# A change to a kernel

A Trainium2 kernel in raw Bass. Each change is traced through the code before it is run; then its result is given, and at the end why.

## The inputs

From the reference program:

~~~python
D_MODEL = 1024
BATCH = 1
SEQ = 512
DEPTH = 2
D_MIX = 1024
M_HEADS = 4
M_HEAD_DIM = 96
M_WIDTH = M_HEADS * M_HEAD_DIM
M_CHUNK = 128
CONV_WIDTH = 4
A_HEADS = 6
A_NOPE = 64
A_ROPE = 32
A_QK_DIM = A_NOPE + A_ROPE
A_V_DIM = 64
A_WIDTH = A_HEADS * A_V_DIM
A_Q_RANK = 256
A_KV_RANK = 128
ROPE_THETA = 10000.0
Q_BLOCK = 128
C_GROUPS = 4
C_GROUP_DIM = 64
C_WIDTH = C_GROUPS * C_GROUP_DIM
C_CHUNK = 128
IN_SIZES = (M_WIDTH, M_WIDTH, M_WIDTH, M_WIDTH, M_HEADS, M_HEADS,
            A_Q_RANK, A_KV_RANK, A_ROPE, C_WIDTH, C_WIDTH)
D_IN = 4 * M_WIDTH + 2 * M_HEADS + A_Q_RANK + A_KV_RANK + A_ROPE + 2 * C_WIDTH
N_GROUPS = 4
EXPERTS_PER_GROUP = 8
N_EXPERTS = N_GROUPS * EXPERTS_PER_GROUP
TOP_K = 2
D_EXPERT = 256
MOE_BLOCK = 256
EPS = 1e-6
D_MIX_2 = D_MODEL
DN_HEADS = 4
DN_DK = 128
DN_DV = 128
DN_CONV = 4
DN_CHUNK = 64
DN_WIDTH = DN_HEADS * DN_DV
DN_KEY_WIDTH = DN_HEADS * DN_DK
GLA_HEADS = 4
GLA_DK = 64
GLA_DV = 128
GLA_GATE_RANK = 16
GLA_TAU = 16.0
def setup_inputs(seed=0):
    out = dict(first_inputs(seed))
    for name, value in second_inputs(seed + 1).items():
        if name != "x":
            out[name + "_2"] = value
    return out
def setup_inputs(seed=0):
    import zlib
    import numpy as np
    out = dict(_drawn_inputs(seed))
    spreads = {}
    factors = {'m_conv_b': 3.524,
     'a_q_norm': 3.674,
     'a_q_head_norm': 4.794,
     'a_k_head_norm': 3.794,
     'c_v_norm': 7.804,
     'mix_out_norm': 2.816,
     'b_group': 8.0,
     'b_expert': 4.661,
     'gla_gate_b_2': 5.212,
     'dn_norm_g_2': 8.0,
     'gla_norm_g_2': 8.0}
    for name, (base, spread) in spreads.items():
        noise = np.random.default_rng([zlib.crc32(name.encode()), seed]).standard_normal(out[name].shape)
        drawn = base * np.exp(spread * noise) if base else spread * noise
        out[name] = jnp.asarray(drawn.astype(out[name].dtype))
    for name, factor in factors.items():
        out[name] = (out[name] * factor).astype(out[name].dtype)
    return out
~~~

## The kernel

This version passes the check below. Parts that the changes do not touch are left out, as marked.

~~~python
from collections import namedtuple
from contextlib import ExitStack
import numpy as np
import concourse.bass as bass
from concourse import mybir
ALU = mybir.AluOpType
ACT = mybir.ActivationFunctionType
AX = mybir.AxisListType
F32 = mybir.dt.float32
I32 = mybir.dt.int32
P = 128
S, D, L = 512, 1024, 2
T = S // P
KD = D // P
# ... lines 15 to 18 left out
AH, NOPE, ROPE, AQ, AV = 6, 64, 32, 96, 64
# ... lines 20 to 47 left out
WROW = KD * 2 * FE + 2 * D
# ... lines 49 to 64 left out
    user, slot, before = [-1] * NSLOT, {}, {}
# ... lines 66 to 137 left out
    c[:, CN["partner"]] = 4 * S
    c[NFULL:NFULL + NTIED, CN["partner"]] = np.arange(NTIED)
    tok = np.arange(T)[None, :] * P + i
    for k in range(2):
        c[:, CN["tokv"] + k * T:CN["tokv"] + (k + 1) * T] = 2 * tok - NOWHERE
        c[:, CN["tokv"] + (2 + k) * T:CN["tokv"] + (3 + k) * T] = 2 * (2 * tok + k) - NOWHERE
    c[:, CN["half"]:CN["half"] + 1] = NOWHERE + i // CAP
    for n in range(LEVELS):
        b = 1 << n
        m = ((i // (2 * b)) == (j // (2 * b))) & ((i // b) % 2 == 1) & ((j // b) % 2 == 0)
        c[:, CN["lvl"] + n * P:CN["lvl"] + (n + 1) * P] = m
        if n == 0:
            c[:, CN["lvlt"]:CN["lvlt"] + P] = m.T
        else:
            c[:, CN["lvl"] + n * P:CN["lvl"] + (n + 1) * P] = m | m.T
    return c
def counted(use):
    place = {u: n for n, u in enumerate(use)}
    assert len(place) == len(use)
    return place, [len(range(b, len(use), 8)) for b in range(8)]
def order_one():
    pair = lambda stage, i: [(stage, 2 * i), (stage, 2 * i + 1)]
    four = lambda stage, i: [(stage, 4 * i + n) for n in range(4)]
    up = lambda i: pair("uq", i) + pair("kv", i)
    scores = lambda h: [("sel", h)] + four("ms", h)
    def attend(u):
        return [("sc", u)] * (u < UNITS) + [("pT", u - 1)] * (1 <= u <= UNITS) + [("av", u - 2)] * (u >= 2)
    use = pair("xT", 0) + [("A", 0)] + pair("xT", 1) + [("A", 1)] + pair("xT", 2) + [("A", 2)] + pair("xT", 3) + [("A", 3)]
    use += [("Q", 0), ("grow", 0), ("grow", 1), ("Q", 1)] + [("cT", i) for i in range(T)] + [("Q", 2)]
    use += up(0) + up(1) + [("Q", 3), ("gcol", 0)] + four("hT", 0) + up(2) + [("Q", 4)] + four("hT", 1) + up(3)
    use += [("Q", 5)] + attend(0) + [("mv", 0)] + attend(1) + [("mv", 1)] + four("hT", 2)
    use += attend(2) + [("mv", 2)] + attend(3) + [("mv", 3)] + attend(4) + [("mo", 0)] + four("hT", 3)
    use += attend(5) + [("mo", 1)] + attend(6) + [("mo", 2)] + attend(7) + [("mo", 3)] + attend(8) + scores(0)
    use += [("wsT", 0)] + attend(9) + scores(1) + [("mout", 0)] + attend(10) + scores(2) + [("mout", 1)]
    use += attend(11) + [("c", 0)] + attend(12) + scores(3) + [("mout", 2)] + attend(13) + [("c", 1), ("mout", 3)]
    use += attend(14) + [("c", 2), ("csg", 0)] + attend(15) + [("csg", 1), ("c", 3)] + attend(16) + attend(17)
    use += pair("yT", 0) + attend(18) + [("wo", 0), ("csg", 2), ("wo", 1)] + pair("yT", 1) + [("csg", 3), ("wo", 2)]
    use += pair("yT", 2) + [("wo", 3)] + pair("fT", 0) + [("wo", 4), ("route", 0)] + pair("yT", 3) + [("wo", 5)]
    use += pair("fT", 1) + [("wo", 6), ("route", 1), ("places", 0), ("wo", 7)] + pair("fT", 2)
    use += [("places", 1), ("route", 2)] + pair("fT", 3) + [("route", 3), ("places", 2), ("table", 0), ("places", 3)]
    use += [("late", 0)]
    return counted(use)
PLAN1, BANK1 = order_one()
def order_two():
    use = [u for i in range(T) for u in (("xT", 2 * i), ("xT", 2 * i + 1), ("N0", i))]
    use += [("N1", 0), ("grT", 0), ("N1", 1), ("gl", 0), ("gl", 1), ("N1", 2), ("N1", 3)]
    use += [("T", 0), ("T", 1), ("T", 2), ("gc", 0), ("T", 3), ("T", 4), ("T", 5), ("kd", 0), ("kd", 1)]
    use += [("T", 6), ("T", 7), ("T", 8), ("ga", 0), ("ga", 1)]
    for t in range(T):
        use += [("T", 9 + t), ("go", t)] + ([("gs", t), ("ga", 2 * t + 2), ("ga", 2 * t + 3)] if t < T - 1 else [])
    use += [("vn", t) for t in range(T)] + [("kn", 0), ("kn", 1), ("T", 13), ("kt", 0), ("kt", 1), ("kn", 2), ("kn", 3)]
    use += [("gb", 0), ("gb", 1), ("T", 14), ("kt", 2), ("kt", 3), ("kk", 0), ("kk", 1), ("T", 15), ("lt", 0), ("lt", 1)]
    use += [("N2", 0), ("N2", 1), ("qsum", 0), ("qk", 0), ("qk", 1), ("N2", 2), ("gb", 2), ("gb", 3), ("N2", 3)]
    use += [("kk", 2), ("kk", 3), ("N3", 0), ("lt", 2), ("qk", 2), ("N3", 1), ("lt", 3), ("qk", 3), ("N3", 2), ("N3", 3)]
    use += [("t1", 0)]
    for s in range(1, T * (LEVELS - 1)):
        use += [("t1", s), ("up", s - 1)] + [("yg", s // 4)] * (s % 4 == 2 and s < 16)
    use += [("V", 0), ("wT", 0), ("up", T * (LEVELS - 1) - 1), ("o", 0), ("sk", 0), ("wT", 1), ("wT", 2)]
    use += [("wo", 0), ("V", 1), ("wo", 1), ("o", 1), ("sk", 1), ("yd", 0), ("V", 2), ("o", 2), ("sk", 2), ("yd", 1)]
    use += [("wo", 2), ("wo", 3), ("V", 3), ("o", 3), ("yd", 2), ("wo", 4), ("wo", 5), ("yd", 3), ("wo", 6), ("wo", 7)]
    return counted(use)
PLAN2, BANK2 = order_two()
PER2 = {
    "w_in2": 16, "w_in0": 80, "w_in1": 64, "lnp": 16, "beta_tanh": 1, "tanh": 24, "g_e": 1, "gg_e": 1, "g_ln": 1,
    "gg_ln": 1, "e_last": 1, "e_own": 1, "e_start": 1, "conv0": 12, "g_exp": 1, "ss_go": 4, "ss_k": 4, "eg": 4,
    "decay": 4, "sq": 4, "mixed": 20, "ss_o": 4, "ln_sq": 4, "pad": 1, "gu": 4, "rs_go": 4, "rs_k": 4, "dn_low": 4,
    "dt_up": 4, "kdec": 4, "kb": 4, "qt": 4, "y_att": 4, "rs_o": 4, "ln_rs": 4, "g_abs": 1, "silu": 24, "gg_abs": 1,
    "gcum_in": 1, "x_own": 1, "x_last": 1, "x_cross": 1, "gcol": 1, "kd": 1, "gla_in": 1, "gm": 1, "conv": 12,
    "gstate": 3, "ny_gla": 4, "d_arg": 4, "masked": 4, "inv0": 4, "inv": 24, "invT": 24, "state": 3, "y_rec": 4,
# ... lines 207 to 214 stand in the diff
    "qka": 4, "a_max": 17, "u_tile": 4, "ss_y": 12, "ms_y": 12, "m_e_used": 16, "masked": 16, "m_z": 4,
    "gelu_arg": 4, "gelu": 4, "ms_v": 4, "c_z": 4, "fn": 4, "choices": 4, "ranks": 4, "rows": 4, "late": 1,
    "r_shift": 1, "y_added": 4, "prm": 0,
}
Programs = namedtuple("Programs", "sync tensor scalar gpsimd vector finish")
class Signals:
    def __init__(self, nc, ctx, sems, per, base):
        self.nc, self.ctx, self.sems, self.per, self.base = nc, ctx, sems, per, base
        self.counted = {}
    def sem(self, name):
        if name not in self.sems:
            self.sems[name] = self.ctx.enter_context(self.nc.semaphore(name))
        return self.sems[name]
    def did(self, name, n=1):
        self.counted[name] = self.counted.get(name, 0) + n
        return self.sem(name), n
    def after(self, layer, name, n):
        return self.sem(name), self.base.get(name, 0) + layer * self.per.get(name, 0) + n
class Banks:
    def __init__(self, psum, sg, plan, per, base):
        self.psum, self.sg, self.plan, self.per, self.base = psum, sg, plan, per, base
    def turn(self, layer, stage, i):
        n = self.plan[stage, i]
        return n % 8, self.base[n % 8] + layer * self.per[n % 8] + n // 8
    def filled(self, layer, stage, i=0):
        b, before = self.turn(layer, stage, i)
        return self.sg.sem(f"bank_full{b}"), before + 1
    def emptied(self, layer, stage, i=0):
        b, before = self.turn(layer, stage, i)
        return self.sg.sem(f"bank_free{b}"), before + 1
    def vacant(self, layer, stage, i=0):
        b, before = self.turn(layer, stage, i)
        return self.sg.sem(f"bank_free{b}"), before
    def writer(self, layer, stage, i=0):
        b, _ = self.turn(layer, stage, i)
        return self.psum[b], (self.sg.sem(f"bank_full{b}"), 1)
    def reader(self, layer, stage, i=0):
        b, _ = self.turn(layer, stage, i)
        return self.psum[b], (self.sg.sem(f"bank_free{b}"), 1)
def block_one(nc, room, A, shared, sg, banks, steps):
    x, cn, ones, half = shared
    with ExitStack():
        def sb(name, shape, dt=F32):
            return room.enter_context(nc.sbuf_tensor("b1_" + name, shape, dt))
        arena = sb("arena", [P, NSLOT * WROW])
        nat = sb("nat", [P, T, D])
        cd = sb("cd", [P, CN["lvl"] - 4 * P])
        prms = sb("prm", [P, L, PCN])
        prbs = sb("prb", [P, L, PBN])
        def piece(at, size, **dims):
            names = list(dims)
            return arena[:, at:at + size].rearrange(f"p ({' '.join(names)}) -> p {' '.join(names)}", **dims), at + size
        natA, at = piece(0, T * NA, t=T, n=NA)
        qkc, at = piece(at, 6 * S, c=6, s=S)
        last, at = piece(at, 2 * S, c=2, s=S)
        work, at = piece(at, 2 * MWORK, a=2, n=MWORK)
        qkT, at = piece(at, 2 * AH * S, c=2, h=AH, s=S)
        qka, at = piece(at, 2 * 2 * AH * AQ, b=2, c=2, h=AH, d=AQ)
        ring2, at = piece(at, KD * 512, n=KD * 512)
        cvn, at = piece(at, T * CW, t=T, n=CW)
        prob, at = piece(at, 2 * S, b=2, s=S)
        probT, at = piece(at, 2 * S, b=2, s=S)
        lead, at = piece(at, S, s=S)
        assert at <= 4 * WROW
        ring0, at = piece(4 * WROW, KD * 512, n=KD * 512)
        ring1, at = piece(at, KD * 512, n=KD * 512)
        actT, at = piece(at, KD * S, k=KD, s=S)
        ring = [ring0, ring1, ring2]
        qT, kT = qkT[0:AQ, 0], qkT[0:AQ, 1]
# ... lines 284 to 294 left out
        q_last, k_last = last[0:MD, 0], last[0:MD, 1]
# ... lines 296 to 317 left out
        trig = sb("trig", [P, 2, T, ROPE // 2])
# ... lines 319 to 323 left out
        gates = sb("gates", [P, 2, T])
# ... lines 325 to 331 left out
        y_rows = nc.dram_tensor("y_rows", (4 * S, 512), F32, kind="Internal").ap()
# ... lines 333 to 354 left out
        yb = arena[:, 0:4 * 2 * D].rearrange("p (q d) -> p q d", q=4)
# ... lines 356 to 365 left out
        did, after = sg.did, sg.after
# ... lines 367 to 380 left out
        def run_sync(sp, ahead):
            def x_in(i):
                sp.dma_start(x[:, i, :], A["x"][tok(i), :]).then_inc(sg.sem(f"y_in{i}"), 16)
            x_in(0)
            sp.dma_start(cn[:, :], A["consts"][:, 0:4 * P]).then_inc(sg.sem("y_in0"), 16)
            x_in(1)
            sp.dma_start(prms[:, :, :], A["pc"].rearrange("l p n -> p l n")).then_inc(*did("prm", 16))
            sp.dma_start(ring[0][:, 0:KD * NA], A["w_a"][0]).then_inc(*did("w_in0", 16))
            x_in(2)
            x_in(3)
            sp.dma_start(cd[:, :], A["consts"][:, 4 * P:CN["lvl"]]).then_inc(*did("const", 16))
            sp.dma_start(posi[:, :], A["positions"]).then_inc(*did("const", 16))
            sp.dma_start(prbs[:, :, :], A["pb"].rearrange("l p n -> p l n")).then_inc(*did("const", 16))
            for l in range(L):
# ... lines 395 to 399 left out
                sp.dma_start(w_uq[:, :, :], A["w_uq"][l].rearrange("(k p) n -> p k n", p=P)).then_inc(*did("w_small", 16))
                sp.dma_start(w_ukv[:, :], A["w_ukv"][l]).then_inc(*did("w_small", 16))
                sp.dma_start(w_s[:, :, :], A["c_w_s"][l].rearrange("g t s -> t g s")).then_inc(*did("w_small", 16))
                sp.dma_start(w_r[:, :, :], A["w_r"][l].rearrange("(k p) n -> p k n", p=P)).then_inc(*did("w_small", 16))
                sp.wait_ge(*filled(l, "A", 3))
                load(0, A["w_384"][l, 2], MW)
                def last_head(c, half):
                    sp.wait_ge(*after(l, "silu", c + 1))
                    sp.dma_start(last[32 * (c % 3):32 * (c % 3) + 32, half, :], qkc[MD:P, c, :]).then_inc(*did("last", 16))
# ... lines 409 to 411 left out
                load(1, A["w_384"][l, 3], MW)
                for c in range(3, 6):
                    last_head(c, 1)
                load(2, A["w_c"][l], 2 * CW)
                sp.wait_ge(*filled(l, "mv", 3))
                load(0, A["w_out1"][l, 0], 512)
                sp.wait_ge(*filled(l, "mo", 3))
                load(1, A["w_out1"][l, 1], 512)
                def experts(b, half=0):
                    upper(b, half)
                    lower(b, half)
                found = {}
                def upper(b, half):
                    kind, n = BLOCKS[b]
                    q, before = SLOT[b, half], SLOT_BEFORE[b, half]
                    by_row = A["w123"].rearrange("(m p) n -> m p n", p=P)
                    used = None
                    if kind == "fixed":
                        rows = A["w123"][(l * NE + n) * P:(l * NE + n + 1) * P, :]
                    else:
                        u = n if kind == "full" else NFULL + 2 * n + half
                        row = sp.value_load(unit_ix[u:u + 1, 0:1], min_val=l * NE, max_val=(l + 1) * NE - 1)
                        if kind == "twin":
                            used = sp.value_load(unit_ix[u:u + 1, 1:2], min_val=0, max_val=1)
                        rows = by_row[bass.ds(row, 1)].rearrange("m p n -> (m p) n")
                    found[b, half] = rows, used
                    at, mid = q * WROW, q * WROW + KD * 512
                    if before >= 0:
                        sp.wait_ge(sg.sem("moe_h"), NB * l + before + 1)
                    sp.dma_start(arena[:, at:mid], rows[:, 0:KD * 512], cond=used).then_inc(sg.sem(f"moe_w{q}"), 16)
                def lower(b, half):
                    q, before = SLOT[b, half], SLOT_BEFORE[b, half]
                    rows, used = found.pop((b, half))
                    mid, end = q * WROW + KD * 512, (q + 1) * WROW
                    if before >= 0:
                        sp.wait_ge(sg.sem("moe_y"), NB * l + before + 1)
                    sp.dma_start(arena[:, mid:end], rows[:, KD * 512:WROW], cond=used).then_inc(sg.sem(f"moe_v{q}"), 16)
                def rows_out(i):
                    sp.wait_ge(*after(l, "fn", i + 1))
                    sp.dma_start(xn_rows[2 * i * P:2 * (i + 1) * P, :].rearrange("(p h) d -> p h d", h=2),
                                 nat[:, i, :].rearrange("p (h d) -> p h d", h=2)).then_inc(*did("xn_out", 16))
                sp.wait_ge(*filled(l, "av", UNITS - 1))
                sp.wait_ge(*filled(l, "mout", MH - 1))
                sp.wait_ge(*filled(l, "csg", T - 1))
                for b in range(4):
                    experts(b)
                for i in range(3):
                    rows_out(i)
                sp.wait_ge(*filled(l, "wo", 2 * T - 1))
                experts(4)
                rows_out(3)
                sp.wait_ge(*filled(l, "route", T - 1))
                sp.wait_ge(*after(l, "rows", 2))
                behind, flagged = None, False
                for load_of in LOADS[NFIX:]:
                    if BLOCKS[load_of[0]][0] == "twin" and not flagged:
                        sp.wait_ge(*after(l, "rows", 3))
                        flagged = True
                    upper(*load_of)
                    if behind is not None:
                        lower(*behind)
                    behind = load_of
                lower(*behind)
                sp.wait_ge(sg.sem("moe_y"), NB * l + NB - TAIL)
                if l < L - 1:
                    load(0, A["w_a"][l + 1], NA)
                    load(1, A["w_384"][l + 1, 0], MW)
                else:
                    ahead(sp)
# ... lines 481 to 488 stand in the diff
                bank, full = writer(l, stage, n)
                for j in range(count):
                    ins = pe.transpose(dst(bank, j), src(j), ident)
                ins.then_inc(*full)
            def turn(l, stage, src, i):
                for n in range(2):
                    transposed(l, stage, 2 * i + n, 4, lambda j: src[:, i, (4 * n + j) * P:(4 * n + j + 1) * P])
            def rows_group(l, stage, slot, width, n, i, between=None):
                w = ring[slot][:, 0:KD * width].rearrange("p (k n) -> p k n", k=KD)
                pe.wait_ge(*vacant(l, stage, n))
                bank, full = writer(l, stage, n)
                for k in range(KD):
                    if k == KD // 2 and between is not None:
                        between()
                    ins = pe.matmul(bank[:, 0:width], actT[:, k, tok(i)], w[:, k, :], start=k == 0, stop=k == KD - 1)
                ins.then_inc(*full)
            def q_chunk(l, c):
                slot = 1 + c // 3
                if c % 3 == 0:
                    pe.wait_ge(*after(l, f"w_in{slot}", 16))
                w = ring[slot][:, 0:KD * MW].rearrange("p (k n) -> p k n", k=KD)
                pe.wait_ge(*vacant(l, "Q", c))
                bank, full = writer(l, "Q", c)
                for k in range(KD):
                    ins = pe.matmul(bank[:, :], w[:, k, tok(c % 3)], actT[:, k, :], start=k == 0, stop=k == KD - 1)
                ins.then_inc(*full)
            def gate_rows(l):
                for n in range(2):
                    transposed(l, "grow", n, T, lambda i: natA[:, i, n * MH:(n + 1) * MH],
                               lambda bank, i: bank[0:MH, tok(i)])
            def gate_columns(l):
                pe.wait_ge(*after(l, "gate_em", 1))
                pe.wait_ge(*vacant(l, "gcol"))
                bank, full = writer(l, "gcol")
                for g, row in enumerate((row_i, row_e)):
                    for i in range(T):
                        ins = pe.transpose(bank[:, (g * T + i) * MH:(g * T + i + 1) * MH], row[:, tok(i)],
                                           ident[0:MH, 0:MH])
                ins.then_inc(*full)
            def ranks(l, i):
                transposed(l, "cT", i, 3, lambda k: natA[:, i, OA_CQ + k * P:OA_CQ + (k + 1) * P])
            def heads_up(l, i):
                if i == 0:
                    pe.wait_ge(*after(l, "w_small", 64))
                pe.wait_ge(*emptied(l, "cT", i))
                for n, (at, width) in enumerate(((0, AH * NOPE), (AH * NOPE, AH * ROPE))):
                    pe.wait_ge(*vacant(l, "uq", 2 * i + n))
                    bank, full = writer(l, "uq", 2 * i + n)
                    for k in range(2):
                        ins = pe.matmul(bank[:, 0:width], cT[:, k, tok(i)], w_uq[:, k, at:at + width],
                                        start=k == 0, stop=k == 1)
                    ins.then_inc(*full)
                for n in range(2):
                    pe.wait_ge(*vacant(l, "kv", 2 * i + n))
                    bank, full = writer(l, "kv", 2 * i + n)
                    pe.matmul(bank[:, 0:384], cT[:, 2, tok(i)], w_ukv[:, n * 384:(n + 1) * 384],
                              start=True, stop=True).then_inc(*full)
            def turn_heads(l, i):
                pe.wait_ge(*after(l, "qka", i + 1))
                for c in range(2):
                    for n in range(2):
                        transposed(l, "hT", 4 * i + 2 * c + n, 3, lambda h: qka[:, i % 2, c, 3 * n + h, :],
                                   lambda bank, h: bank[0:AQ, tok(h)])
            def attend(l, u):
                if u < UNITS:
                    i, hs = UNIT[u]
                    w = (i + 1) * P
                    if hs[0] == 0:
                        for n in range(4):
# ... lines 558 to 561 left out
                    for n, h in enumerate(hs):
# ... lines 563 to 568 left out
                if u >= 2:
# ... lines 570 to 573 left out
                    for n, h in enumerate(hs):
# ... lines 575 to 578 left out
            def m_scores(l, h):
# ... lines 580 to 582 left out
                elif h == MH - 1:
                    pe.wait_ge(*after(l, "last", 96))
# ... lines 585 to 646 left out
            for l in range(L):
# ... lines 648 to 650 left out
                def a_group(i):
                    for n in range(2):
                        pe.wait_ge(*emptied(l, "xT", 2 * i + n))
                    if i == 0:
                        pe.wait_ge(*after(l, "w_in0", 16))
                    rows_group(l, "A", 0, NA, i, i, (lambda: x_tile(i + 1)) if i < T - 1 else None)
                def mv(i):
                    if i == 0:
                        pe.wait_ge(*after(l, "w_in0", 32))
                    rows_group(l, "mv", 0, MW, i, i)
                def mo(i):
                    if i == 0:
                        pe.wait_ge(*after(l, "w_in1", 32))
                    rows_group(l, "mo", 1, MW, i, i)
                def c_group(i):
                    if i == 0:
                        pe.wait_ge(*after(l, "w_in2", 32))
# ... lines 668 to 747 left out
                def places_of(i):
# ... lines 749 to 756 left out
                    for dst, terms in sums:
                        for m, (a, b) in enumerate(terms):
# ... lines 759 to 860 left out
        def run_scalar(act):
# ... lines 862 to 875 left out
            def a_rows(l, i):
                act.wait_ge(*filled(l, "A", i))
                if i >= 2:
                    act.wait_ge(*after(l, "ss_a", i - 1))
                bank, free = reader(l, "A", i)
                act.activation(natA[:, i, :], bank[:, 0:NA], ACT.Copy)
                for n, (o, w) in enumerate(((OA_CQ, QR), (OA_CKV, KVR), (OA_KR, ROPE))):
                    ins = act.activation(ebuf[:, i % 2, o:o + w], bank[:, o:o + w], ACT.Square,
                                         accum_out=stats[:, n, i:i + 1])
                ins.then_inc(*did("ss_a"))
                act.wait_ge(*after(l, "ss_a", i + 1))
                act.nop().then_inc(*free)
            def conv_first(l, c):
# ... lines 889 to 892 left out
                act.activation(qkc[:, c, :], bank[:, :], ACT.Identity, bias=prms[:, l, b:b + 1],
                               scale=prms[:, l, w:w + 1]).then_inc(*did("conv0"))
# ... lines 895 to 922 left out
            def attend(l, u):
                if u < UNITS:
# ... lines 925 to 930 left out
                    for n, h in enumerate(hs):
# ... lines 932 to 989 left out
            for l in range(L):
                def x_squares(i):
                    act.wait_ge(*(after(l - 1, "y_added", i + 1) if l else (sg.sem(f"y_in{i}"), 16 if i else 32)))
                    act.activation(nat[:, i, :], x[:, i, :], ACT.Square, scale=1.0 / 32,
                                   accum_out=lnx[:, 0, i:i + 1]).then_inc(*did("ln_sq"))
# ... lines 995 to 1011 left out
                if l == 0:
                    act.wait_ge(*after(0, "angles", 1))
                    act.activation(trig[:, 0, :, :], ang[:, 3, :, :], ACT.Sin)
                    act.activation(trig[:, 1, :, :], ang[:, 1, :, :], ACT.Sin).then_inc(*did("trig"))
# ... lines 1016 to 1019 left out
                act.activation(row_e, row_e, ACT.Exp).then_inc(*did("g_e"))
                act.wait_ge(*after(l, "g_e", 1))
                act.activation(row_e, row_e, ACT.Ln, bias=1.0).then_inc(*did("g_ln"))
# ... lines 1023 to 1128 left out
        def run_gpsimd(pool):
            chain = steps["pool"]
            def link(ins):
                chain[0] += 1
                ins.then_inc(sg.sem("pool_step"), 1)
                pool.wait_ge(sg.sem("pool_step"), chain[0])
# ... lines 1135 to 1163 left out
            for l in range(L):
                for i in range(T):
                    pool.wait_ge(*after(l, "ln_sq", i + 1))
# ... lines 1167 to 1192 left out
                pool.wait_ge(*after(l, "xn_out", 16 * T))
# ... lines 1194 to 1201 left out
                def scatter(b):
                    pool.wait_ge(sg.sem("moe_y_out"), NB * l + b + 1)
                    pool.indirect_dma_start(
                        out=y_rows, out_offset=bass.IndirectOffsetOnAxis(
# ... lines 1206 to 1220 left out
        def run_vector(dve):
            chain = steps["dve"]
            def link(ins):
                chain[0] += 1
                ins.then_inc(sg.sem("dve_step"), 1)
                dve.wait_ge(sg.sem("dve_step"), chain[0])
# ... lines 1227 to 1230 left out
            def stt(out, a, s, b, op0, op1):
                return dve.scalar_tensor_tensor(out=out, in0=a, scalar=s, in1=b, op0=op0, op1=op1)
# ... lines 1233 to 1237 left out
            def small_tables(l):
# ... lines 1239 to 1242 left out
                for n, (g, k) in enumerate(((0, 0), (1, 1), (0, 1), (1, 0))):
                    gains = prbs[:, l, qh + NOPE + g * half_d:qh + NOPE + (g + 1) * half_d]
                    stt(tq[:, n], trig[:, k], root, every(gains, T), ALU.mult, ALU.mult)
                link(tt(krot[:, 0], natA[:, :, OA_KR:OA_KR + ROPE], every(prbs[:, l, kh + NOPE:kh + AQ], T), ALU.mult))
                for n in range(2):
                    tt(krot[:, 1, :, n * half_d:(n + 1) * half_d], krot[:, 0, :, 0:half_d], trig[:, n], ALU.mult)
                    ins = tt(krot[:, 2, :, n * half_d:(n + 1) * half_d], krot[:, 0, :, half_d:], trig[:, 1 - n], ALU.mult)
# ... lines 1250 to 1252 left out
            def rank_norms(l):
                dve.wait_ge(*after(l, "ss_a", T))
# ... lines 1255 to 1259 left out
            def conv(l, c):
                w = PC["cw"] + 4 * c
                dve.wait_ge(*after(l, "conv0", c + 1))
# ... lines 1263 to 1274 left out
            def gates_in(l):
                for n, row in enumerate((row_i, row_f)):
# ... lines 1277 to 1282 left out
            def gates_run(l):
                dve.wait_ge(*after(l, "g_ln", 1))
# ... lines 1285 to 1378 left out
                dve.wait_ge(*filled(l, "mout", h))
                bank, free = reader(l, "mout", h)
                n = bank[:, 0:T * (MD + 1)].rearrange("p (t d) -> p t d", t=T)
                z = nat[:, :, h * MD:(h + 1) * MD]
                stt(z, z, 1.0, n[:, :, 0:MD], ALU.add, ALU.mult).then_inc(*did("m_z"))
                link(dve.tensor_copy(den[:, h, :], n[:, :, MD]))
                dve.engine_nop().then_inc(*free)
                link(stt(den[:, h, :], den[:, h, :], -1.0, den[:, h, :], ALU.mult, ALU.max))
                link(tt(den[:, h, :], den[:, h, :], cols[:, 1, :, h], ALU.max))
                link(tt(den[:, h, :], den[:, h, :], den[:, h, :], ALU.mult))
            def y_sums(l, n, groups, d):
                dve.wait_ge(*after(l, "sq", n + 1))
                at = Y_AT[n]
                dve.tensor_reduce(ssy[:, 0, at:at + groups],
                                  sqy[:, n % 2, 0:groups * d].rearrange("p (g d) -> p g d", g=groups), AX.X,
                                  ALU.add).then_inc(*did("ss_y"))
                dve.wait_ge(*after(l, "ss_y", n + 1))
                return ssy[:, 0, at:at + groups], ssy[:, 1, at:at + groups]
            def m_sums(l, n, h):
                s, ms = y_sums(l, n, T, MD)
                stt(ms, den[:, h, :], 4 * EPS, s, ALU.mult, ALU.add).then_inc(*did("ms_y"))
            def a_sums(l, n, i):
                s, ms = y_sums(l, n, AH, AV)
                link(tt(att_max[:, i, :], att_sum[:, i, :], att_sum[:, i, :], ALU.mult))
                stt(ms, att_max[:, i, :], EPS, s, ALU.mult, ALU.add).then_inc(*did("ms_y"))
            def c_sums(l, n, i):
                s, ms = y_sums(l, n, CG, CD)
                ts(ms, s, 4 * EPS, None, ALU.add).then_inc(*did("ms_y"))
            def gelu_arg(l, i):
                dve.wait_ge(*after(l, "gelu_sq", i + 1))
                bank, _ = reader(l, "c", i)
                stt(gelu[:, i % 2, :], gelu[:, i % 2, :], 1.0, bank[:, :], ALU.add, ALU.mult).then_inc(*did("gelu_arg"))
            def gelu_out(l, i):
                dve.wait_ge(*after(l, "gelu_tanh", i + 1))
                bank, free = reader(l, "c", i)
                g = gelu[:, i % 2, :]
                v = cvn[:, i, :]
                link(stt(v, g[:, CW:], 1.0, bank[:, CW:], ALU.add, ALU.mult))
                stt(nat[:, i, MW + AW:], g[:, 0:CW], 1.0, bank[:, 0:CW], ALU.add, ALU.mult).then_inc(*did("gelu"))
                dve.wait_ge(*after(l, "gelu", i + 1))
                dve.engine_nop().then_inc(*free)
                link(tt(gelu[:, i % 2, 0:CW], v, v, ALU.mult))
                at = VN_AT + (i % 2) * CG
                if i >= 2:
                    dve.wait_ge(*after(l, "cvn", i - 1))
                link(dve.tensor_reduce(ssy[:, 0, at:at + CG],
                                       gelu[:, i % 2, 0:CW].rearrange("p (g d) -> p g d", g=CG), AX.X, ALU.add))
                ts(ssy[:, 1, at:at + CG], ssy[:, 0, at:at + CG], 1.0 / CD, 4 * EPS, ALU.mult, ALU.add).then_inc(*did("ms_v"))
            def spatial_out(l, i):
                dve.wait_ge(*filled(l, "csg", i))
                bank, free = reader(l, "csg", i)
                for g in range(CG):
                    u = nat[:, i, MW + AW + g * CD:MW + AW + (g + 1) * CD]
                    ins = stt(u, bank[:, g * CD:(g + 1) * CD], prms[:, l, PC["cb"] + g:PC["cb"] + g + 1], u,
                              ALU.add, ALU.mult)
                ins.then_inc(*did("c_z"))
                dve.wait_ge(*after(l, "c_z", i + 1))
                dve.engine_nop().then_inc(*free)
            def turned_gates(l):
                dve.wait_ge(*filled(l, "wsT"))
                bank, free = reader(l, "wsT")
                tt(w_s[:, :, :], bank[:, :].rearrange("p (g s) -> p g s", g=CG), every(upper, CG), ALU.mult).then_inc(*free)
            def residual(l, i):
                for c in range(2):
                    dve.wait_ge(*filled(l, "wo", 2 * i + c))
                    bank, free = reader(l, "wo", 2 * i + c)
                    tt(x[:, i, c * 512:(c + 1) * 512], x[:, i, c * 512:(c + 1) * 512], bank[:, :], ALU.add).then_inc(*free)
            def normed(l, i):
                dve.wait_ge(*after(l, "rs_f", i + 1))
                ts(nat[:, i, :], x[:, i, :], lnx[:, 5, i:i + 1]).then_inc(*did("fn"))
            def added(l, i):
# ... lines 1450 to 1455 stand in the diff
                    dve.wait_ge(sg.sem(f"y_in{i}"), 16 if i else 32)
            def choice(l, i):
                dve.wait_ge(*emptied(l, "route", i))
                gl, el = lg[:, i, 0:NG], lg[:, i, NG:]
                best = lambda n: rsm[:, n, i:i + 1]
                biased, ranked, group = (rg[:, n, i, :] for n in range(3))
                local, marked, first, second = (e8[:, i, n, :] for n in range(4))
                near = r1[:, 3, i, :]
                by_group = lambda ap: ap.rearrange("p (g e) -> p g e", g=NG)
                def first_max(src, rank, dst, n):
                    link(dve.tensor_reduce(best(n), src, AX.X, ALU.max))
                    link(stt(dst[0], src, best(n), rank, ALU.is_equal, ALU.mult))
                    link(dve.tensor_reduce(best(n + 1), dst[0], AX.X, ALU.max))
                    return ts(dst[1], dst[0], best(n + 1), None, ALU.is_equal)
                tt(near, el, prbs[:, l, PB["be"]:PB["be"] + NE], ALU.add)
                link(tt(biased, gl, prbs[:, l, PB["bg"]:PB["bg"] + NG], ALU.add))
                link(first_max(biased, w4, (ranked, group), 0))
                link(tt(by_group(near), by_group(near), bc(group, EG), ALU.mult))
                link(dve.tensor_reduce(local, near.rearrange("p (g e) -> p e g", g=NG), AX.X, ALU.add))
                link(first_max(local, w32[:, 0:EG], (marked, first), 2))
                link(stt(local, first, -2 * BIG, local, ALU.mult, ALU.add))
                link(first_max(local, w32[:, 0:EG], (marked, second), 4))
                link(tt(marked, first, second, ALU.add))
                if i >= 2:
                    link(tt(places[:, i, :], r1[:, 2, 0, :] if i == 2 else places[:, i - 1, :], r1[:, 2, i - 1, :], ALU.add))
                tt(by_group(r1[:, 2, i, :]), bc(group, EG), every(marked, NG), ALU.mult).then_inc(*did("choices"))
                for k, one in enumerate((first, second)):
                    ins = tt(by_group(hot[:, k, i, :]), bc(group, EG), every(one, NG), ALU.mult)
                link(ins)
                for v in range(2):
                    at = CX["tokv"] + 2 * T * v
                    value = cd[:, at:at + 2 * T].rearrange("p (k t) -> p k t", k=2)[:, :, i]
                    ins = tt(onec[:, :, i, v, :], hot[:, :, i, 0:NFIX], bc(value, NFIX), ALU.mult)
                link(ins)
            def rank(l, i):
                dve.wait_ge(*filled(l, "places", i))
                bank, free = reader(l, "places", i)
                prod = pickw[:, 0:2, :]
                pos = pick[:, 0, :, i]
                link(tt(prod, hot[:, :, i, :], every(bank[:, 0:NE], 2), ALU.mult))
                if i < T - 1:
                    dve.engine_nop().then_inc(*free)
                link(dve.tensor_reduce(pos, prod, AX.X, ALU.add))
                tt(onej[:, :, i, :], every(cd[:, CX["place"]:CX["place"] + P], 2), bc(pos, P),
                   ALU.is_equal).then_inc(*did("ranks"))
            def logits(l, i):
                dve.wait_ge(*filled(l, "route", i))
                bank, free = reader(l, "route", i)
                dve.tensor_copy(lg[:, i, :], bank[:, 0:RW]).then_inc(*free)
            def angles():
                dve.wait_ge(*after(0, "const", 48))
                link(dve.tensor_copy(posf[:, :], posi[:, :]))
                for i in range(T):
                    link(ts(ang[:, 0, i, :], freq, posf[:, i:i + 1]))
                magic = 12582912.0
                link(ts(ang[:, 2, :, :], ang[:, 0, :, :], float(1 / (2 * np.pi)), magic, ALU.mult, ALU.add))
                link(ts(ang[:, 2, :, :], ang[:, 2, :, :], magic, None, ALU.subtract))
                for k, c in enumerate((6.28125, 0.0019350051879882812, 3.0199159819e-07)):
                    link(stt(ang[:, 1, :, :], ang[:, 2, :, :], -c, ang[:, 0 if k == 0 else 1, :, :], ALU.mult, ALU.add))
                pi = 3.1415925
                link(ts(ang[:, 3, :, :], ang[:, 1, :, :], float(np.pi / 2), None, ALU.add))
                link(ts(ang[:, 2, :, :], ang[:, 3, :, :], pi, None, ALU.is_gt))
                link(stt(ang[:, 3, :, :], ang[:, 2, :, :], float(-2 * np.pi), ang[:, 3, :, :], ALU.mult, ALU.add))
                link(ts(ang[:, 1, :, :], ang[:, 1, :, :], pi, -pi, ALU.min, ALU.max))
                ts(ang[:, 3, :, :], ang[:, 3, :, :], pi, -pi, ALU.min, ALU.max).then_inc(*did("angles"))
            for l in range(L):
                def xn(i):
                    dve.wait_ge(*after(l, "ln_rs", i + 1))
                    ts(nat[:, i, :], x[:, i, :], lnx[:, 2, i:i + 1]).then_inc(*did("ln_done"))
# ... lines 1525 to 1537 left out
                dve.wait_ge(*after(0, "trig", 1))
# ... lines 1539 to 1778 left out
                def gate_values():
# ... lines 1780 to 1782 left out
                    link(tt(gates[:, :, :], t1, every(m[13], 2), ALU.mult))
# ... lines 1784 to 1823 left out
def block_two(nc, room, A, shared, sg, banks, steps, x_done, out):
    x, cn, ones = shared[0:3]
    half = shared[3][:, 0:DH]
    with ExitStack():
        def sb(name, shape, dt=F32):
            return room.enter_context(nc.sbuf_tensor("b2_" + name, shape, dt))
        y = sb("y", [P, T, D])
# ... lines 1831 to 1837 left out
        lnp = sb("lnp", [P, 2 * D])
# ... lines 1839 to 1876 left out
        did, after = sg.did, sg.after
# ... lines 1878 to 1892 left out
        def first_weights(sp):
            sp.dma_start(ring[2][:, 0:KD * NW0], A["w_n2a"][0]).then_inc(*did("w_in2", 16))
            sp.dma_start(ring[0][:, 0:KD * NW1], A["w_n2b"][0, 0]).then_inc(*did("w_in0", 16))
            sp.dma_start(ring[1][:, :], A["w_t2"][0, 0]).then_inc(*did("w_in1", 16))
        def run_sync(sp):
            sp.dma_start(prm[:, :, :], A["pc2"].rearrange("l p n -> p l n")).then_inc(*did("w_small", 16))
            sp.dma_start(w_g2[:, :, :], A["w_g2"].rearrange("l r n -> r l n")).then_inc(*did("w_small", 16))
            sp.dma_start(lvl[:, :, :], A["consts"][:, CN["lvl"]:CNN].rearrange(
                "p (n m) -> p n m", n=LEVELS + 1)).then_inc(*did("w_small", 16))
            for l in range(L):
                if l:
                    sp.wait_ge(*filled(l - 1, "V", T - 1))
                    sp.dma_start(ring[2][:, 0:KD * NW0], A["w_n2a"][l]).then_inc(*did("w_in2", 16))
                    sp.wait_ge(*filled(l - 1, "wo", 2 * T - 1))
                    sp.dma_start(ring[0][:, 0:KD * NW1], A["w_n2b"][l, 0]).then_inc(*did("w_in0", 16))
                    sp.dma_start(ring[1][:, :], A["w_t2"][l, 0]).then_inc(*did("w_in1", 16))
# ... lines 1909 to 1911 left out
                sp.dma_start(ring[0][:, :], A["w_t2"][l, 1]).then_inc(*did("w_in0", 16))
                sp.wait_ge(*filled(l, "T", 3))
                sp.dma_start(ring[1][:, :], A["w_t2"][l, 2]).then_inc(*did("w_in1", 16))
                sp.wait_ge(*filled(l, "T", 7))
                sp.dma_start(ring[0][:, :], A["w_t2"][l, 3]).then_inc(*did("w_in0", 16))
                sp.wait_ge(*filled(l, "T", 11))
                sp.dma_start(ring[1][:, 0:KD * NW1], A["w_n2b"][l, 1]).then_inc(*did("w_in1", 16))
                sp.wait_ge(*filled(l, "T", 15))
                sp.dma_start(ring[0][:, 0:KD * NW1], A["w_n2b"][l, 2]).then_inc(*did("w_in0", 16))
                sp.wait_ge(*filled(l, "N2", 3))
                sp.dma_start(ring[1][:, :], A["w_out2"][l, 0]).then_inc(*did("w_in1", 16))
                sp.wait_ge(*filled(l, "N3", 3))
                sp.dma_start(ring[0][:, :], A["w_out2"][l, 1]).then_inc(*did("w_in0", 16))
# ... lines 1925 to 1928 left out
        def run_tensor(pe):
# ... lines 1930 to 2108 left out
            for l in range(L):
                turn_x(l, 0)
                pe.wait_ge(*after(l, "w_in2", 16))
# ... lines 2112 to 2115 left out
                pe.wait_ge(*after(l, "w_in0", 16))
# ... lines 2117 to 2126 left out
                pe.wait_ge(*after(0, "w_small", 48))
# ... lines 2128 to 2188 left out
                pe.wait_ge(*after(l, "w_in1", 48))
# ... lines 2190 to 2202 left out
                pe.wait_ge(*after(l, "w_in0", 64))
# ... lines 2204 to 2249 left out
        def run_scalar(act):
# ... lines 2251 to 2273 left out
            def conv_first(l, u):
# ... lines 2275 to 2278 left out
                act.activation(qkv[:, c, :], bank[:, :], ACT.Identity, scale=prm[:, l, w:w + 1]).then_inc(*did("conv0"))
# ... lines 2280 to 2312 left out
            for l in range(L):
# ... lines 2314 to 2319 left out
                act.wait_ge(*after(0, "w_small", 48))
                act.activation(sm[:, 0, :, :], nat[:, :, O2_B:O2_B + DH], ACT.Tanh, scale=0.5).then_inc(*did("beta_tanh"))
                act.activation(rf[:, 3, 0:DH], prm[:, l, PC2["alog"]:PC2["alog"] + DH], ACT.Exp)
                for i in range(T):
# ... lines 2324 to 2327 left out
                    if i == 1:
                        act.wait_ge(*after(l, "g_abs", 1))
                        act.activation(sm[:, 5, :, :], sm[:, 4, :, :], ACT.Exp).then_inc(*did("g_e"))
                act.wait_ge(*after(l, "gg_abs", 1))
                act.activation(arg, arg, ACT.Exp).then_inc(*did("gg_e"))
                act.wait_ge(*after(l, "g_e", 1))
                act.activation(sm[:, 6, :, :], sm[:, 5, :, :], ACT.Ln, bias=1.0).then_inc(*did("g_ln"))
# ... lines 2335 to 2426 left out
                def ln_squares(i):
                    act.wait_ge(*after(l, "ln_mean", i + 1))
                    act.activation(squared, x[:, i, :], ACT.Square, bias=lns[:, 0, i:i + 1],
                                   accum_out=lns[:, 1, i:i + 1]).then_inc(*did("ln_sq"))
# ... lines 2431 to 2451 left out
        def run_gpsimd(pool):
            chain = steps["pool"]
            def link(ins):
                chain[0] += 1
                ins.then_inc(sg.sem("pool_step"), 1)
                pool.wait_ge(sg.sem("pool_step"), chain[0])
# ... lines 2458 to 2469 left out
            def ln_norm(l, i):
                pool.wait_ge(*after(l, "ln_sq", i + 1))
                link(pool.tensor_scalar(lns[:, 3, i:i + 1], lns[:, 1, i:i + 1], 1.0 / D, EPS, ALU.mult, ALU.add))
# ... lines 2473 to 2529 left out
        def run_vector(dve, added):
            chain = steps["dve"]
            def link(ins):
                chain[0] += 1
                ins.then_inc(sg.sem("dve_step"), 1)
                dve.wait_ge(sg.sem("dve_step"), chain[0])
# ... lines 2536 to 2539 left out
            def stt(out, a, s, b, op0, op1):
                return dve.scalar_tensor_tensor(out=out, in0=a, scalar=s, in1=b, op0=op0, op1=op1)
# ... lines 2542 to 2548 left out
            def conv(l, u):
                c = CHUNK2[4 + u]
                w = PC2["cw"] + 4 * c
                dve.wait_ge(*after(l, "conv0", u + 1))
# ... lines 2553 to 2698 left out
            def ln_mean(l, i):
                for c in range(2):
                    dve.wait_ge(*emptied(l, "wo", 2 * i + c))
                ts(lns[:, 0, i:i + 1], lns[:, 4, i:i + 1], lns[:, 5, i:i + 1], -1.0 / D, ALU.add,
# ... lines 2703 to 2708 left out
                stt(y[:, i, :], x[:, i, :], lns[:, 0, i:i + 1], lnp[:, 0:D], ALU.add, ALU.mult).then_inc(
                    sg.sem("dve_step"), 1)
            def ln_scale(l, i):
                dve.wait_ge(*after(l, "ln_rs", i + 1))
                dve.wait_ge(sg.sem("dve_step"), middle[i])
                stt(x[:, i, :], y[:, i, :], lns[:, 2, i:i + 1], lnp[:, D:2 * D], ALU.mult, ALU.add).then_inc(
                    *did("ln_done"))
            for l in range(L):
# ... lines 2717 to 2725 left out
                dve.wait_ge(*after(0, "w_small", 48))
# ... lines 2727 to 2748 left out
                dve.wait_ge(*after(l, "g_ln", 1))
# ... lines 2750 to 2892 left out
        def finish():
            once = ("w_small", "gst_zero", "stored")
# ... lines 2895 to 2897 left out
def build(nc, A, out):
    with ExitStack() as ctx:
        x, cn, ones, half = (ctx.enter_context(nc.sbuf_tensor(name, shape, F32)) for name, shape in (
            ("x", [P, T, D]), ("cn", [P, 4 * P]), ("ones", [P, P]), ("half", [P, 64])))
# ... lines 2902 to 2942 left out
def lay_out(v):
    v = {k: np.asarray(a) for k, a in v.items()}
    A = {"x": v["x"].reshape(S, D), "positions": np.ascontiguousarray(v["positions"].reshape(T, P).T),
# ... lines 2946 to 2962 left out
    w2 = v["w2"].reshape(L * NE, 2, P, D).transpose(0, 2, 1, 3).reshape(L * NE * P, 2 * D)
# ... lines 2964 to 2993 left out
    A["ln2"] = np.stack([np.broadcast_to(np.concatenate([v["ln_g_2"][l], v["ln_b_2"][l]]), (P, 2 * D)) for l in range(L)])
    return {k: np.ascontiguousarray(a) for k, a in A.items()}
def kernel(**inputs):
# ... lines 2997 to 3002 left out
    out = nc.dram_tensor("out", (S, D), F32, kind="ExternalOutput").ap()
    build(nc, A, out)
    r = run_bass_kernel_spmd(nc, [arrays], core_ids=[0])
    return r.results[0]["out"].reshape(1, S, D)
~~~

## The check

Each version is built for the chip and then run in the instruction-level simulator with its race detector on. The run must end, and the outputs must be finite and agree with the reference within bounds. A version can fail by a data race, a semaphore race, a deadlock, NaN or inf, wrong values, a read of memory that it has not written, or a refusal by the build. The simulator fills memory that was never written with NaN and refuses most reads of bytes that still belong to an earlier tile.

## Change 1, to the kernel above

~~~diff
--- before.py
+++ after.py
@@ -207,8 +207,8 @@
     "ln_mean": 4, "ln_done": 4,
 }
 PER1 = {
-    "w_in0": 48, "const": 24, "w_in1": 48, "w_in2": 32, "w_small": 64, "last": 96, "xn_out": 64, "y_in0": 16,
-    "y_in1": 16, "y_in2": 16, "y_in3": 16, "ln_sq": 4, "ss_a": 4, "trig": 0, "conv0": 6, "g_e": 1, "g_ln": 1,
+    "w_in0": 48, "const": 24, "w_in1": 48, "w_in2": 32, "w_small": 64, "last": 96, "xn_out": 64, "y_in0": 32,
+    "y_in1": 32, "y_in2": 32, "y_in3": 32, "ln_sq": 4, "ss_a": 4, "trig": 0, "conv0": 6, "g_e": 1, "g_ln": 1,
     "tanh": 6, "gate_em": 1, "sq_q": 4, "sq_k": 4, "sq": 12, "decay": 12, "gelu_sq": 4, "gelu_tanh": 4, "ss_f": 4,
     "r_exp": 1, "ones": 0, "ln_rs": 4, "pad": 1, "rs_c": 1, "rs_k": 4, "y_att": 4, "y_rec": 4, "cvn": 4, "y_c": 4,
     "rs_f": 4, "ln_done": 4, "angles": 0, "ms_c": 1, "g_abs": 1, "conv": 6, "gate_mx": 1, "silu": 6, "ss_k": 4,
@@ -481,8 +481,10 @@
                 for r in range(3):
                     sp.wait_ge(sg.sem(f"moe_scattered{r}"), 16 * len(range(r, NB, 3)) * (l + 1))
                 for i in range(T):
-                    sp.dma_start(yb[:, i, :], y_rows.rearrange("(t p k) d -> t p (k d)", p=P, k=4)[i]).then_inc(
-                        *did(f"y_in{i}", 16))
+                    for k in range(2):
+                        sp.dma_start(yb[:, i, k * D:(k + 1) * D],
+                                     y_rows.rearrange("(t p k h) d -> t k p (h d)", p=P, k=2, h=2)[i, k]).then_inc(
+                            *did(f"y_in{i}", 16))
         def run_tensor(pe):
             def transposed(l, stage, n, count, src, dst=lambda bank, j: bank[:, j * P:(j + 1) * P]):
                 pe.wait_ge(*vacant(l, stage, n))
@@ -1450,6 +1452,7 @@
                 if l:
                     dve.wait_ge(*after(l - 1, f"y_in{i}", 32 if i else 48))
                     link(stt(x[:, i, :], yb[:, i, 0:D], gates[:, 0, i:i + 1], x[:, i, :], ALU.mult, ALU.add))
+                    dve.wait_ge(*after(l - 1, f"y_in{i}", 48 if i else 64))
                     stt(x[:, i, :], yb[:, i, D:2 * D], gates[:, 1, i:i + 1], x[:, i, :], ALU.mult,
                         ALU.add).then_inc(*did("y_added"))
                 else:
~~~

### Trace

1. The diff has four places.
 - `PER1`: `y_in0`..`y_in3` go from 16 to 32 per layer.
 - `run_sync`, block one: the load of `yb[:, i, :]` becomes two DMAs, k = 0 and 1, each into `yb[:, i, k*D:(k+1)*D]`, each adding 16 to `y_in{i}`.
 - The source view of `y_rows` becomes `(t p k h) d -> t k p (h d)`.
 - `added`: a second wait, 48 (64 for i = 0), stands before the second `stt`; the first wait is unchanged.

2. Shapes and addresses. `y_rows` is (2048, 512). With t=4, p=128, k=2, h=2 the row is ((t*128+p)*2+k)*2+h. The old view had k4 = 2k+h, so columns 0..1023 are k4 = 0, 1 and columns 1024..2047 are k4 = 2, 3. For [i, k] the new view gives [128, 1024], with h stepping 512 and d stepping 1, one contiguous run of 1024. The destination is [128, 1024] of `yb`, whose q row is 2*D = 2048 wide. The bytes land where they did. Partitions come from dim 0 on the SBUF side. This closes.

3. Are source and destination free when the second DMA starts? Both DMAs follow `sp.wait_ge(sg.sem(f"moe_scattered{r}"), ...)` for r = 0..2, and that loop precedes all eight. The wait on `moe_y` is earlier still on the same queue. The two halves are disjoint in `yb`, and `yb` ends at column 8192, below ring0 at 4*WROW = 4*10240 = 40960, so the `load(0, ...)` issued before is not touched. No new data overlap between writers.

4. Layer arithmetic. For i = 1, `x_in` adds 16 outside `did`. Layer 0 adds 16 twice: 32, then 48. `after(0, "y_in1", 32)` is 32 and the later wait is 48. Layer 1 adds again: 64, then 80. With `PER1` at 32, `after(1, ...)` gives 64 and 80. For i = 0, `x_in` and `cn` make 32. Layer 0 gives 48 and 64; layer 1 gives 80 and 96; `after(1, ...)` gives 32+48 = 80 and 32+64 = 96. The count per layer through `did` is 32, equal to the constant. No deadlock comes from the numbers. The base and the final accounting lie in lines left out; nothing printed disagrees.

5. Who can satisfy the first wait, 32 for i = 1? The intended increment is all 16 of the k = 0 DMA. Between its issue and the k = 1 issue on `sp` there is no wait at all, so both are in flight, both counting on `y_in1`. The value starts at 16 and the wait needs 16 more. Does the queue order their completion? The Trainium skill's DMA page says it does not: up to 16 engines finish independently, each posting its own +1, and with two DMAs in flight on one semaphore a wait can pass before the earlier has fully landed. For example, 15 increments from k = 0 and one from k = 1 give 32 while a sixteenth of the partitions, or fewer, of the first half are outstanding. With 128 partitions on both sides k is 16 engines, so this split is possible.

6. What reads after that wait? `link(stt(x[:, i, :], yb[:, i, 0:D], gates[:, 0, i:i + 1], ...))` reads exactly the half written by the k = 0 DMA. The added wait for 48 comes after this read and cannot protect it. The same holds for i = 0 at 48 out of a final 64, for i = 2 and 3, and for the layer 1 values 64 and 80.

7. Does earlier shared use of a semaphore resolve this? On `y_in0`, `x_in(0)` and `cn` are both in flight, but the reader waits for 32, the full sum. `const` is waited at 48 for three DMAs, `w_small` at 64 for four, `xn_out` at 16*T. Those waits need every increment; the new first wait is a partial total with another increment outstanding, so it differs in kind.

8. Second read. The wait for 48 (64) is the full total, so both halves have landed by then. `y_added` is signalled after it, and `x_squares` of the next layer waits on `y_added`, so later writers of the arena that follow it stay behind both DMAs. The added wait directly follows `link`, whose `dve_step` wait orders the write of `x` before the second `stt` reads it. This part closes.

9. Weighing: addresses, totals and the second half hold. The first partial wait on `y_in{i}` can be met by increments of either DMA, on every tile and layer. The unordered read of `yb` is a consequence of that, so the forecast is that the ambiguous wait is reported as a semaphore race first, with a plain data race as the nearer alternative.

Verdict before the run: it fails with a semaphore race (chance of passing: 6 in 100).

### Result

The version failed with a semaphore race.

~~~text
SemaphoreRace: DVE (I-14981) waits for semaphore $100 y_in0 >= 48, which can be met by SP (I-1546) (incremented it to 48) and also by SP (I-1547) (incremented it to 64): on hardware the wait may pass after either.
~~~

## Trying a fix

Steps 5 and 6 already found this fault. The message ties it to layer 0, tile 0: DVE waits for `y_in0` >= 48, reachable through I-1546 or I-1547. A separate semaphore for k = 1 makes each wait count only its own half; `PER1` must follow.

~~~diff
--- before.py
+++ after.py
@@ -208,6 +208,7 @@
 }
 PER1 = {
-    "w_in0": 48, "const": 24, "w_in1": 48, "w_in2": 32, "w_small": 64, "last": 96, "xn_out": 64, "y_in0": 32,
-    "y_in1": 32, "y_in2": 32, "y_in3": 32, "ln_sq": 4, "ss_a": 4, "trig": 0, "conv0": 6, "g_e": 1, "g_ln": 1,
+    "w_in0": 48, "const": 24, "w_in1": 48, "w_in2": 32, "w_small": 64, "last": 96, "xn_out": 64, "y_in0": 16,
+    "y_in1": 16, "y_in2": 16, "y_in3": 16, "ln_sq": 4, "ss_a": 4, "trig": 0, "conv0": 6, "g_e": 1, "g_ln": 1,
+    "y_second0": 16, "y_second1": 16, "y_second2": 16, "y_second3": 16,
     "tanh": 6, "gate_em": 1, "sq_q": 4, "sq_k": 4, "sq": 12, "decay": 12, "gelu_sq": 4, "gelu_tanh": 4, "ss_f": 4,
     "r_exp": 1, "ones": 0, "ln_rs": 4, "pad": 1, "rs_c": 1, "rs_k": 4, "y_att": 4, "y_rec": 4, "cvn": 4, "y_c": 4,
@@ -485,5 +486,5 @@
                         sp.dma_start(yb[:, i, k * D:(k + 1) * D],
                                      y_rows.rearrange("(t p k h) d -> t k p (h d)", p=P, k=2, h=2)[i, k]).then_inc(
-                            *did(f"y_in{i}", 16))
+                            *did((f"y_in{i}", f"y_second{i}")[k], 16))
         def run_tensor(pe):
             def transposed(l, stage, n, count, src, dst=lambda bank, j: bank[:, j * P:(j + 1) * P]):
@@ -1453,5 +1454,5 @@
                     dve.wait_ge(*after(l - 1, f"y_in{i}", 32 if i else 48))
                     link(stt(x[:, i, :], yb[:, i, 0:D], gates[:, 0, i:i + 1], x[:, i, :], ALU.mult, ALU.add))
-                    dve.wait_ge(*after(l - 1, f"y_in{i}", 48 if i else 64))
+                    dve.wait_ge(*after(l - 1, f"y_second{i}", 16))
                     stt(x[:, i, :], yb[:, i, D:2 * D], gates[:, 1, i:i + 1], x[:, i, :], ALU.mult,
                         ALU.add).then_inc(*did("y_added"))
~~~

For tile 0, `y_in0` reaches 48 and then 64 over the two layers, and `y_second0` reaches 16 and then 32, so each wait needs one whole DMA. The next layer's loads into `yb` follow `y_added`, which follows both waits. The new risks are four more semaphores against the limit, and accounting in left-out lines that may name every semaphore. Both look small, since `did` and `PER1` agree at 16 per layer. Chance of passing: 88 in 100.

The patched version passed the check.

The run confirms that a semaphore per half ends the race and that 16 per layer fits; it was not run on a chip. The patch cures the fault and gives up no overlap, only four more semaphores. "count only its own half" is false for `y_in{i}`: it also holds the 16 of `x_in`, 32 on tile 0, in the full total. That the next layer's loads into `yb` follow `y_added` rests partly on left-out lines.

## Why change 1 failed

The message says that the wait may pass after either DMA's increment. The Trainium skill's DMA page gives the reason: a DMA's 16 increments come from engines that finish independently, so two DMAs in flight on one semaphore can fill each other's count.

The passing kernel had one load of all 2*D columns per tile and waited for its full total. By that page a chip could read stale `yb` too; not run.

The trace in hindsight. The forecast was right. Steps 5 and 6 decided it. Step 4's 48 and 64 for tile 0 match the message.

Step 3 is false in "4*WROW = 4*10240 = 40960": `WROW = KD * 2 * FE + 2 * D` is 8*512 + 2048 = 6144, taking `FE` as `D_EXPERT`, so 24576. `yb` still ends below, at 8192.

Step 8's claim about later writers of the arena rests on left-out lines, as does step 4's about the base; the patched version's pass leaves no complaint about the arena, but with 16 per layer on `y_in{i}` it does not test the 32.

To carry over. When two DMAs count on the same semaphore, as after one DMA is split, check whether any wait asks for less than the sum while both may be in flight; a later wait for the full sum does not protect a read placed before it.
